# A change to a kernel

A Trainium2 kernel in Tile. Each change is traced through the code before it is run; then its result is given, and at the end why.

## The inputs

From the reference program:

~~~python
D_MODEL = 1024
BATCH = 1
SEQ = 128
DEPTH = 2
DEC_BATCH = 1
DEC_SEQ = 256
PAST_LEN = 128
GRID_W = 64
HA = 4
DK_A = 64
DV_A = 64
WA = HA * DK_A
HB = 4
DQK_B = 32
DV_B = 64
WB = HB * 2 * DQK_B
HC = 4
DK_C = 64
DV_C = 64
WC = HC * DK_C
HD = 4
DK_D = 64
DV_D = 64
WD = HD * DK_D
N_BRANCH = 4
BRANCH_W = 256
FFN_DIM = 2816
SHORT_CONV = 3
CHUNK = 64
Q_BLOCK = 128
ROPE_BASE = 10000.0
EPS = 1e-6
N_MOD = 9
IN_SIZES = (WA, WA, WA, WA, 2 * HA, 2 * HA,
            WB, WB, HB * DV_B,
            WC, WC, WC, WC, 2 * HC, 2 * HC,
            WD, WD, WD, WD,
            N_BRANCH * D_MODEL)
N_IN = sum(IN_SIZES)
kernel_name = 'hybrid_diffusion_trunk_step'
~~~

The reference program's inputs, by name, type and shape:

~~~text
x_prompt: float32 [1, 128, 1024]
x_sample: float32 [1, 256, 1024]
cache_diff_k: float32 [1, 2, 4, 128, 64]
cache_diff_v: float32 [1, 2, 4, 128, 64]
state_delta: float32 [1, 2, 2, 4, 64, 64]
state_mlstm_C: float32 [1, 2, 2, 4, 64, 64]
state_mlstm_n: float32 [1, 2, 2, 4, 64]
state_mlstm_m: float32 [1, 2, 2, 4]
state_ret: float32 [1, 2, 2, 4, 64, 64]
c: float32 [1, 1024]
c_ctx: float32 [1024]
w_ada: float32 [2, 1024, 9216]
b_ada: float32 [2, 9216]
norm_g: float32 [2, 3, 1024]
ffn_w_gate: float32 [2, 2, 1024, 2816]
ffn_w_up: float32 [2, 2, 1024, 2816]
ffn_w_down: float32 [2, 2, 2816, 1024]
w_in: float32 [2, 1024, 7968]
dn_conv_w: float32 [2, 3, 768]
dn_a_log: float32 [2, 2, 4]
dn_dt_bias: float32 [2, 2, 4]
dn_norm_g: float32 [2, 64]
da_qn_g: float32 [2, 32]
da_kn_g: float32 [2, 32]
da_lambda: float32 [2, 4, 32]
da_norm_g: float32 [2, 64]
ml_i_bias: float32 [2, 2, 4]
ml_f_bias: float32 [2, 2, 4]
ml_norm_g: float32 [2, 64]
ret_decay_logit: float32 [2, 2, 4]
ret_norm_g: float32 [2, 64]
w_branch: float32 [2, 4, 256, 1024]
w_out: float32 [2, 1024, 1024]
~~~

## The kernel

This version passes the check below. Parts that the changes do not touch are left out, as marked.

~~~python
import math
from contextlib import ExitStack, contextmanager
import concourse.bass as bass
import concourse.tile as tile
from concourse import mybir
F32 = mybir.dt.float32
F32R = mybir.dt.float32r
I32 = mybir.dt.int32
AF = mybir.ActivationFunctionType
ALU = mybir.AluOpType
AX = mybir.AxisListType.X
PSUM = bass.MemoryType.PSUM
DRAM = bass.MemoryType.DRAM
D = 1024
T = 384
TP = 128
KD = 8
FF = 2816
KF = 22
EPS = 1e-6
RANGES = ((0, 128), (128, 384))
C_AQ, C_AK, C_AV, C_AZ = 0, 256, 512, 768
# ... lines 23 to 27 left out
C_MERGE = 3872
K_ID, K_UF, K_UB, K_LF, K_LB, K_REL, K_PF, K_PB, K_SEL = [128 * i for i in range(9)]
# ... lines 30 to 35 stand in the diff
    i = np.arange(128)
    c = np.zeros((128, NCONST), np.float32)
    c[:, K_ID:K_ID + 128] = np.eye(128)
# ... lines 39 to 53 left out
    ar = ((t // 64).astype(f32)[:, None] * freqs).astype(f32)
    ac = ((t % 64).astype(f32)[:, None] * freqs).astype(f32)
    cos32 = np.concatenate([np.cos(ar), np.cos(ar), np.cos(ac), np.cos(ac)], 1)
    sin32 = np.concatenate([-np.sin(ar), np.sin(ar), -np.sin(ac), np.sin(ac)], 1)
    rope = np.stack([np.tile(cos32, (1, 8)), np.tile(sin32, (1, 8))], 1).astype(f32)
    rope = np.ascontiguousarray(rope.reshape(2, 128, 2, 256).transpose(1, 0, 2, 3))
# ... lines 60 to 65 stand in the diff
        self.I, self.O = ins, outs
        self.cst_ap, self.rope_ap = cst, rope
        self.es = ExitStack()
    def pool(self, name, bufs=1, space=None, **kw):
        if space is None:
            return self.tc.tile_pool(name=name, bufs=bufs, reuse_waits="tile", **kw)
        return self.tc.tile_pool(name=name, bufs=bufs, space=space, **kw)
    def open_base(self):
        e = self.es.enter_context
        self.const = e(self.pool("const"))
        self.wp = e(self.pool("wp"))
# ... lines 77 to 82 stand in the diff
    def mmps(self, n=T, name="mm"):
        return self.pm.tile([128, n], F32, tag="mm", name=name)
    def mxps(self, shape, name="mx"):
        return self.px.tile(shape, F32, tag="mx", name=name)
    def newton(self, out, src, scale, eps, n):
# ... lines 88 to 92 left out
        for _ in range(3):
# ... lines 94 to 96 left out
    def split_unit(self, src, shape):
        nc = self.nc
        hi = self.wp.tile(shape, F32R, tag="whi", name="whi", bufs=3)
        lo = self.wp.tile(shape, F32R, tag="wlo", name="wlo", bufs=3)
        nc.scalar.copy(hi, src)
        nc.vector.tensor_tensor(lo, src, hi.bitcast(F32), op=ALU.subtract)
        return hi, lo
    def load_raw(self, ap, shape):
        raw = self.wp.tile(shape, F32, tag="raw", name="raw", bufs=3)
        self.nc.sync.dma_start(raw, ap)
        return raw
    def wcols(self, w, c0, n=256):
        return self.load_raw(w[:, c0:c0 + n].rearrange("(k p) n -> p k n", p=128), [128, KD, n])
    def mm3(self, ps, w, x, start, stop):
        nc = self.nc
        nc.tensor.matmul(ps, w[0], x[0], start=start, stop=False)
        nc.tensor.matmul(ps, w[0], x[1], start=False, stop=False)
        nc.tensor.matmul(ps, w[1], x[0], start=False, stop=stop)
    def block(self, ps, w, x, nk=KD):
        for k in range(nk):
            self.mm3(ps, (w[0][:, k], w[1][:, k]), (x[0][:, k], x[1][:, k]), k == 0, k == nk - 1)
    def setup(self):
        nc, I = self.nc, self.I
        self.cst = self.const.tile([128, NCONST], F32, name="cst")
        nc.sync.dma_start(self.cst, self.cst_ap)
        self.xT = self.wp.tile([128, KD, T], F32, tag="xy", name="xT", bufs=1)
# ... lines 123 to 129 stand in the diff
            cp = self.mxps([128, 16])
            nc.tensor.transpose(cp, crow, self.k(K_ID)[0:16, 0:16])
            nc.scalar.activation(out=self.cond, in_=cp, func=AF.Silu)
            for l in range(2):
                rows = ip.tile([128, 128], F32, name=f"rows{l}")
                nc.scalar.dma_start(rows[R_G:R_G + 24], I["norm_g"][l].rearrange("n (k p) -> (n k) p", p=128))
                nc.scalar.dma_start(rows[R_B:R_B + 72], I["b_ada"][l].rearrange("(m p) -> m p", p=128))
                nc.scalar.dma_start(rows[R_CV:R_CV + 18], I["dn_conv_w"][l].rearrange("t (k p) -> (t k) p", p=128))
                for i, nm in enumerate(("dn_norm_g", "da_norm_g", "ml_norm_g", "ret_norm_g")):
                    nc.scalar.dma_start(
                        rows[R_NG + i:R_NG + i + 1].rearrange("o (r d) -> o r d", r=2),
                        I[nm][l:l + 1].unsqueeze(1).to_broadcast([1, 2, 64]),
# ... lines 142 to 152 left out
            for b in range(3):
                xr = ip.tile([128, D], F32, tag="xr", name="xr", bufs=2)
                nc.sync.dma_start(xr, I["x_prompt"][0] if b == 0 else I["x_sample"][0, 128 * (b - 1):128 * b])
                for hf in range(2):
                    tp = self.mxps([128, 4, 128])
                    for kk in range(4):
                        c0 = (hf * 4 + kk) * 128
                        nc.tensor.transpose(tp[:, kk], xr[:, c0:c0 + 128], self.k(K_ID))
                    nc.vector.tensor_copy(self.xT[:, 4 * hf:4 * hf + 4, 128 * b:128 * b + 128], tp)
    def ada_rows(self, l, mod, p):
        nc = self.nc
        cond = self.cond.rearrange("p (s k) -> p k s", s=2)
        row = p.tile([2, D], F32, tag="mrow", name="mrow", bufs=2)
        for hf in range(2):
            ps = self.pm.tile([2, 512], F32, tag="mm", name="arow")
            for j in range(2):
                raw = self.wcols(self.I["w_ada"][l], mod * D + 512 * hf + 256 * j)
                for kk in range(KD):
                    nc.tensor.matmul(ps[:, 256 * j:256 * j + 256], cond[:, kk], raw[:, kk],
                                     start=(kk == 0 and j == 0), stop=(kk == KD - 1 and j == 1))
            nc.scalar.copy(row[:, 512 * hf:512 * hf + 512], ps)
        tp = self.mxps([128, 8, 2])
        for kk in range(KD):
            nc.tensor.transpose(tp[:, kk], row[:, 128 * kk:128 * kk + 128], self.k(K_ID)[0:2, 0:2])
        b = self.prm[l][:, R_B + 8 * mod:R_B + 8 * mod + 8]
        nc.vector.tensor_tensor(self.mods[l][:, :, 8 * mod:8 * mod + 8].rearrange("p s k -> p k s"), tp,
                                b.unsqueeze(2).to_broadcast([128, 8, 2]), op=ALU.add)
    def ada(self, l, mod):
        nc = self.nc
        xa = self.wp.tile([128, 2, 32], F32, tag="xa", name="xa", bufs=2)
        for j in range(4):
            raw = self.wcols(self.I["w_ada"][l], mod * D + 256 * j)
            acc = [self.wp.tile([128, 256], F32, tag="acc", name="acc", bufs=4) for _ in range(2)]
# ... lines 186 to 190 left out
                t = self.wp.tile([128, 256], F32, tag="acc", name="acct", bufs=4)
# ... lines 192 to 194 left out
                tr = self.wp.tile([128, 256], F32, tag="acc", name="accr", bufs=4)
# ... lines 196 to 200 left out
        ps = self.mxps([128, 2, 8])
# ... lines 202 to 213 left out
    def sq_begin(self):
        self.sqacc = self.wp.tile([128, T], F32, tag="sqacc", name="sqacc", bufs=1)
        self.sqn = 0
# ... lines 217 to 234 left out
        ps = self.mxps([128, 3])
# ... lines 236 to 247 left out
            t = self.wp.tile([128, T], F32, tag="nt", name="nt", bufs=2)
# ... lines 249 to 257 left out
    def gates(self, l, n, f):
        g = self.small.tile([128, 2, 8], F32, tag="gt", name="gt")
        self.nc.vector.tensor_scalar_mul(g, self.mods[l][:, :, (3 * n + 2) * 8:(3 * n + 3) * 8], f)
        return g
    def resid(self, g, d, ps):
        nc = self.nc
        for s, (a, e) in enumerate(RANGES):
            nc.vector.scalar_tensor_tensor(
                self.xT[:, d, a:e], ps[:, a:e], g[:, s, d:d + 1], self.xT[:, d, a:e], op0=ALU.mult, op1=ALU.add
            )
        self.sq_add(d)
    def ffn(self, l, i, jobs):
        nc, I = self.nc, self.I
        g = None
# ... lines 272 to 320 stand in the diff
            w = self.split_unit(raw[:, :, 128 * m:128 * m + 128], [128, KD, 128])
            ps = self.mmps()
            self.block(ps, w, self.h)
            evac(m, ps)
    def proj_tm(self, l, c0, evac):
        raw = self.wcols(self.I["w_in"][l], c0)
        w = [self.split_unit(raw[:, 4 * m:4 * m + 4], [128, 4, 256]) for m in range(2)]
        for b in range(3):
            ps = self.mmps(256)
            for k in range(KD):
# ... lines 331 to 334 left out
                self.nc.tensor.matmul(ps, xl, hi, start=False, stop=(k == KD - 1))
            evac(b, ps)
    def proj_gates(self, l, raw=None):
        nc = self.nc
        raw = self.wp.tile([128, KD, 128], F32, tag="raw", name="raw", bufs=3)
        nc.vector.memset(raw, 0.0)
        wi = self.I["w_in"][l].rearrange("(k p) n -> p k n", p=128)
        for i, c0 in enumerate((C_BETA, C_ALPHA, C_CI, C_CF)):
            nc.sync.dma_start(raw[:, :, 32 * i:32 * i + 8], wi[:, :, c0:c0 + 8])
        w = self.split_unit(raw, [128, KD, 128])
        ps = self.mmps()
        self.block(ps, w, self.h)
# ... lines 347 to 356 stand in the diff
        nc.vector.tensor_tensor(ov, ov, r.unsqueeze(2).to_broadcast([128, 12, 64]), op=ALU.mult)
        gc = self.prm[l][:, R_NG + m:R_NG + m + 1] if gcol is None else gcol
        out = self.bp.tile([128, 2, T], F32, tag="br", name="br", bufs=4)
        for f in range(2):
            tp = self.mxps([128, T])
            for b in range(3):
                nc.tensor.transpose(tp[:, 128 * b:128 * b + 128], o[:, b, 128 * f:128 * f + 128], self.k(K_ID))
            if gate is None:
                nc.vector.tensor_scalar_mul(out[:, f], tp, gc)
            else:
                nc.vector.scalar_tensor_tensor(out[:, f], tp, gc, gate[:, f], op0=ALU.mult, op1=ALU.mult)
# ... lines 368 to 374 stand in the diff
    def log1p_exp_neg(self, out, e, shape):
        nc = self.nc
        z = self.small.tile(shape, F32, tag="lz%d" % len(shape), name="lz")
        q = self.small.tile(shape, F32, tag="lq%d" % len(shape), name="lq")
# ... lines 379 to 397 left out
    def gate_stage(self, l, keep, p):
        nc, I = self.nc, self.I
# ... lines 400 to 406 left out
        tp = self.mxps([128, 3, 128])
        for b in range(3):
            nc.tensor.transpose(tp[:, b], grow[:, 128 * b:128 * b + 128], self.k(K_ID))
        gt = p.tile([128, 3, 4, 8], F32, tag="gtok", name="gtok")
# ... lines 411 to 455 left out
        be = p.tile([36, 3], F32, tag="be", name="be")
# ... lines 457 to 467 left out
        mr = p.tile([36, T], F32, tag="mr", name="mr")
# ... lines 469 to 528 left out
    def mix_ret(self, l, p):
        nc, I = self.nc, self.I
# ... lines 531 to 562 left out
        self.proj_fm(l, C_DK, lambda m, ps: nc.scalar.mul(kT[:, m], ps, 0.125))
        self.proj_tm(l, C_DV, lambda b, ps: nc.scalar.copy(v[:, b], ps))
        self.proj_fm(l, C_DG, lambda m, ps: self.silu_gate(p, gate[:, m], ps))
        qx = p.tile([128, 2, 2, 2, 128], F32, name="rqx")
        for d in range(2):
            for a in range(2):
                nc.gpsimd.tensor_tensor(qx[:, d, a], qT[:, a, 128:T].rearrange("p (b t) -> p b t", b=2),
                                        qd[:, d, a].unsqueeze(1).to_broadcast([128, 2, 128]), op=ALU.mult)
        kx = {}
        def kscaled(b, ds):
            tp = self.mxps([128, 256])
# ... lines 574 to 580 stand in the diff
        def outer(b, d):
            ps = self.mxps([128, 2, 2, 64])
            for a in range(2):
                nc.tensor.matmul(fl(ps[:, a]), kx[b, d][:, 128 * a:128 * a + 128], v[:, b, 128 * a:128 * a + 128],
                                 start=(a == 0), stop=(a == 1))
# ... lines 586 to 592 stand in the diff
                    hs = slice(64 * r, 64 * r + 64)
                    ts = slice(128 * b, 128 * b + 128)
                    nc.tensor.matmul(ps[:, a], kT[hs, a, ts], qT[hs, a, ts], start=(a == 0), stop=(a == 1))
                nc.vector.tensor_tensor(at[:, r::2], ps, dm[:, 0, r::2], op=ALU.mult)
            ps = self.mxps([128, 256])
            first = True
            if state:
                for d in range(2):
                    for a in range(2):
                        nc.tensor.matmul(ps[:, 128 * a:128 * a + 128], qx[:, d, a, b - 1], fl(state[d][:, d, a]),
# ... lines 603 to 619 left out
        attend(2, (S1, S))
        attend(0, None)
# ... lines 622 to 628 stand in the diff
                nc.sync.dma_start(self.O["new_ret"][0, l, d].rearrange("(a r) k v -> r k a v", r=2)[r], t[hs])
        return self.finish(p, l, 3, o, gate)
    def mix_mlstm(self, l, p):
        nc, I = self.nc, self.I
        mb = p.tile([128, 2, 4, T], F32, name="mb")
        for d in range(2):
            nc.sync.dma_start(mb[:, d], self.scrM[d].unsqueeze(0).to_broadcast([128, 4, T]))
        sip = self.pair_rows(p, self.scrS, "sip")
        S = self.load_states(p, I["state_mlstm_C"][0, l], 65, "cs0", I["state_mlstm_n"][0, l])
# ... lines 638 to 657 left out
        for b in (1, 2, 0):
            for d in range(2):
                ts = slice(128 * b, 128 * b + 128)
                for h in range(4):
                    nc.vector.tensor_scalar(mb[:, d, h, ts], mb[:, d, h, ts], self.av[:, d, b, h:h + 1], 0.0,
                                            op0=ALU.subtract, op1=ALU.max)
                nc.scalar.activation(out=mb[:, d, :, ts], in_=mb[:, d, :, ts], func=AF.Exp, scale=-1.0)
                nc.gpsimd.tensor_tensor(mb[:, d, :, ts], mb[:, d, :, ts],
                                        self.k((K_UF, K_UB)[d]).unsqueeze(1).to_broadcast([128, 4, 128]), op=ALU.mult)
        kx = {}
        def kscaled(b, ds):
            tp = self.mxps([128, 256])
# ... lines 670 to 676 stand in the diff
        def outer(b, d):
            ps = self.mxps([128, 2, 2, 65])
            for a in range(2):
                nc.tensor.matmul(fl(ps[:, a]), kx[b, d][:, 128 * a:128 * a + 128], fl(v[:, b, 2 * a:2 * a + 2]),
# ... lines 681 to 696 left out
        def attend(b, state):
# ... lines 698 to 705 left out
            for d in range(2):
# ... lines 707 to 713 left out
                for h in range(4):
                    nc.tensor.matmul(ps[:, h], mb[:, d, h, ts], v[:, b, h], start=first, stop=(h == 3))
# ... lines 716 to 721 left out
                ov = o[:, b].rearrange("p (h d) -> p h d", h=4)
                db = dn.unsqueeze(2).to_broadcast([128, 4, 64])
# ... lines 724 to 730 stand in the diff
        attend(2, (S1, S))
        attend(0, None)
# ... lines 733 to 739 stand in the diff
                nc.sync.dma_start(self.O["new_mlstm_C"][0, l, d].rearrange("(a r) k v -> r k a v", r=2)[r], t[hs, :, 0:64])
                nc.sync.dma_start(self.O["new_mlstm_n"][0, l, d].rearrange("(a r) (k o) -> r k a o", r=2, o=1)[r],
                                  t[hs, :, 64:65])
        return self.finish(p, l, 2, o, gate)
    def mix_attn(self, l, p):
        nc, I = self.nc, self.I
        lam0 = 0.8 - 0.6 * math.exp(-0.3 * l)
# ... lines 747 to 749 left out
        nc.sync.dma_start(gn[:, 0], I["da_qn_g"][l:l + 1].to_broadcast([128, 32]))
# ... lines 751 to 768 left out
        self.proj_tm(l, C_BK, lambda b, ps: nc.scalar.copy(x[b][:, 1], ps))
        self.proj_tm(l, C_BV, lambda b, ps: nc.scalar.copy(v[:, b], ps))
# ... lines 771 to 774 left out
        tp = self.mxps([128, 2, 128])
        for a in range(2):
            nc.tensor.transpose(tp[:, a], fl(ck[:, 2 * a:2 * a + 2]), self.k(K_ID))
        nc.scalar.copy(kTs[:, :, 0:128], tp)
        ss = p.tile([128, 3, 16], F32, name="bss")
# ... lines 780 to 786 stand in the diff
            xg = xf.rearrange("p (g d) -> p g d", d=32)
            nc.vector.tensor_tensor(xg, xg, rr[:, b].unsqueeze(2).to_broadcast([128, 16, 32]), op=ALU.mult)
            for i in range(2):
                xi = x[b][:, i].rearrange("p (g d) -> p g d", d=32)
                nc.gpsimd.tensor_tensor(xi, xi, gn[:, i].unsqueeze(1).to_broadcast([128, 8, 32]), op=ALU.mult)
            if b == 0:
# ... lines 793 to 799 stand in the diff
                        x[b][:, i].rearrange("p (g a e) -> p g a e", a=2, e=8)[:, :, ::-1],
                        rope[:, b - 1, 1].rearrange("p (g a e) -> p g a e", a=2, e=8), op=ALU.mult)
                nc.gpsimd.tensor_tensor(x[b], x[b], rope[:, b - 1, 0].unsqueeze(1).to_broadcast([128, 2, 256]), op=ALU.mult)
                nc.gpsimd.tensor_tensor(x[b], x[b], t, op=ALU.add)
            tp = self.mxps([128, 4, 128])
            for i in range(4):
                nc.tensor.transpose(tp[:, i], xf[:, 128 * i:128 * i + 128], self.k(K_ID))
# ... lines 807 to 810 left out
        for b in (1, 2, 0):
            kb = (0,) if b == 0 else (3, 1, 2)
            n = 128 * len(kb)
            for h in range(4):
                a, r = h // 2, h % 2
                es, rs = [], self.small.tile([128, 2], F32, tag="bsum", name="bsum")
                for i in range(2):
                    hs = slice(64 * r + 32 * i, 64 * r + 32 * i + 32)
                    ps = self.mxps([128, n])
                    nc.tensor.matmul(ps, qT[hs, b, a], (kTp if b == 0 else kTs)[hs, a], start=True, stop=True,
                                     tile_position=(64 * r + 32 * i, 0))
# ... lines 822 to 828 stand in the diff
                nc.vector.tensor_tensor(rs[:, 1:2], rs[:, 1:2], nlam, op=ALU.mult)
                nc.vector.tensor_scalar_mul(es[1], es[1], rs[:, 1:2])
                nc.vector.scalar_tensor_tensor(es[0], es[0], rs[:, 0:1], es[1], op0=ALU.mult, op1=ALU.add)
# ... lines 832 to 880 stand in the diff
                nc.sync.dma_start(
                    W[:, d, b],
                    self.scrA[4 * d:4 * d + 4, 128 * b:128 * b + 128].unsqueeze(0).to_broadcast([128, 4, 128]))
# ... lines 884 to 889 left out
        for d in range(2):
            for b in range(3):
                nc.vector.tensor_tensor(kd[:, d, b], W[:, d, b, :, 127 if d == 0 else 0], self.cg(d, b), op=ALU.subtract)
# ... lines 893 to 895 left out
        for d in range(2):
# ... lines 897 to 903 stand in the diff
        self.newton(rr.rearrange("p b g -> p (b g)"), ss.rearrange("p b g -> p (b g)"), 1.0, EPS, 24)
        nc.vector.tensor_scalar_mul(rr[:, :, 0:4], rr[:, :, 0:4], 0.125)
        kq = p.tile([128, 3, 2, 2, 128], F32, name="akq")
        for b in range(3):
            g = qk[b].rearrange("p (g d) -> p g d", d=64)
            nc.vector.tensor_tensor(g, g, rr[:, b].unsqueeze(2).to_broadcast([128, 8, 64]), op=ALU.mult)
            tp = self.mxps([128, 2, 2, 128])
            for i in range(4):
                nc.tensor.transpose(tp[:, i % 2, 1 - i // 2], qk[b][:, 128 * i:128 * i + 128], self.k(K_ID))
            nc.scalar.copy(kq[:, b], tp)
# ... lines 914 to 925 left out
        for b in range(3):
            for r in range(2):
                ps = self.mxps([128, 2, 2, 128])
                hs = slice(64 * r, 64 * r + 64)
                for a in range(2):
                    nc.tensor.matmul(fl(ps[:, a]), kq[hs, b, a, 0], fl(kq[hs, b, a]), start=(a == 0), stop=(a == 1))
# ... lines 932 to 937 left out
        s1 = self.dr.tile([24, 4, 32, 32], F32, tag="scr1", name="scr1")
        s2 = self.dr.tile([24, 4, 32, 32], F32, tag="scr2", name="scr2")
        Zu = Z.rearrange("p d b h t -> p (d b h) t")
# ... lines 941 to 967 stand in the diff
            nc.sync.dma_start(R[qs, :, qs], s2[:, q].rearrange("u i j -> i u j"))
        R = R.rearrange("p (d b h) t -> p d b h t", d=2, b=3)
        for d in range(2):
            for b in range(3):
                nc.gpsimd.tensor_tensor(Z[:, d, b], Z[:, d, b],
                                        self.k((K_LF, K_LB)[d]).unsqueeze(1).to_broadcast([128, 4, 128]), op=ALU.mult)
                nc.gpsimd.tensor_tensor(W[:, d, b], W[:, d, b],
                                        self.k((K_UF, K_UB)[d]).unsqueeze(1).to_broadcast([128, 4, 128]), op=ALU.mult)
        S = self.load_states(p, I["state_delta"][0, l], 64, "as0")
# ... lines 977 to 979 left out
        seen = set()
# ... lines 981 to 988 stand in the diff
            for h in range(4):
                nc.tensor.matmul(gp[:, h], Z[:, d, b, h], R[:, d, b, h], start=(h == 0), stop=(h == 3))
            nc.scalar.copy(Z[:, d, b], gp)
            if state is not None:
                ps = self.mxps([128, 256])
                for a in range(2):
                    nc.tensor.matmul(ps[:, 128 * a:128 * a + 128], kq[:, b, a, 0], fl(state[:, d, a]),
                                     start=(a == 0), stop=(a == 1))
                nc.vector.tensor_tensor(h4(x0), h4(ps), eg[:, d, b].unsqueeze(2).to_broadcast([128, 4, 64]), op=ALU.mult)
                nc.vector.tensor_tensor(x, x, x0, op=ALU.subtract)
            ps = self.mxps([128, 256])
# ... lines 1000 to 1006 stand in the diff
                ps = self.mxps([128, 256])
# ... lines 1008 to 1014 stand in the diff
            if state is not None:
                for a in range(2):
                    nc.tensor.matmul(ps[:, 128 * a:128 * a + 128], qx[:, d, a, 128 * b - 128:128 * b], fl(state[:, d, a]),
# ... lines 1018 to 1025 left out
            else:
                nc.scalar.copy(o[:, b], ps)
# ... lines 1028 to 1034 stand in the diff
            for a in range(2):
                nc.tensor.matmul(fl(ps[:, a]), kx[:, 128 * a:128 * a + 128], x[:, 128 * a:128 * a + 128],
# ... lines 1037 to 1046 left out
        for d in range(2):
            step(2 - d, d, S1)
# ... lines 1049 to 1060 stand in the diff
        nc.scalar.copy(br[0], o)
        nc.vector.tensor_tensor(br[1], o, br[0].bitcast(F32), op=ALU.subtract)
        raws = [self.load_raw(I["w_branch"][l, m, :, 512 * i:512 * i + 512].rearrange("(k p) n -> p k n", p=128),
                              [128, 2, 512]) for i in range(2)]
        for j in range(4):
            rg = self.wcols(I["w_in"][l], C_MERGE + 1024 * m + 256 * j)
            if j % 2 == 0:
                wb = self.split_unit(raws[j // 2], [128, 2, 512])
            for q in range(2):
                d = 2 * j + q
                w = self.split_unit(rg[:, :, 128 * q:128 * q + 128], [128, KD, 128])
                ps = self.mmps(name="mg")
                self.block(ps, w, self.h)
                s = self.wp.tile([128, T], F32, tag="nt", name="mgs", bufs=2)
                nc.scalar.activation(out=s, in_=ps, func=AF.Tanh, scale=0.5)
                pb = self.mmps(name="pb")
                c = slice(128 * (d % 4), 128 * (d % 4) + 128)
                for kk in range(2):
                    self.mm3(pb, (wb[0][:, kk, c], wb[1][:, kk, c]), (br[0][:, kk], br[1][:, kk]), kk == 0, kk == 1)
# ... lines 1080 to 1083 left out
                    nc.gpsimd.tensor_tensor(y[:, d], y[:, d], s, op=ALU.add)
    def mixers(self, l):
# ... lines 1086 to 1106 stand in the diff
            hi = self.wp.tile([128, KD, T], F32R, tag="hhi", name="yhi", bufs=1)
            lo = self.wp.tile([128, KD, T], F32R, tag="hlo", name="ylo", bufs=1)
            for k in range(KD):
                nc.scalar.copy(hi[:, k], y[:, k])
                nc.vector.tensor_tensor(lo[:, k], y[:, k], hi[:, k].bitcast(F32), op=ALU.subtract)
            self.xT = self.wp.tile([128, KD, T], F32, tag="xy", name="xT", bufs=1)
            nc.sync.dma_start(self.xT, xs)
            self.sq_begin()
            for j in range(4):
                raw = self.wcols(self.I["w_out"][l], 256 * j)
                for q in range(2):
                    w = self.split_unit(raw[:, :, 128 * q:128 * q + 128], [128, KD, 128])
                    ps = self.mmps(name="wo")
                    self.block(ps, w, (hi, lo))
# ... lines 1121 to 1127 stand in the diff
                    tp = self.mxps([128, 4, 128])
                    for kk in range(4):
                        nc.tensor.transpose(tp[:, kk], self.xT[:, 4 * hf + kk, 128 * b:128 * b + 128], self.k(K_ID))
                    nc.scalar.copy(t[:, 512 * hf:512 * hf + 512], fl(tp))
                nc.sync.dma_start(self.O["yp"][0] if b == 0 else self.O["ys"][0, 128 * (b - 1):128 * b], t)
    def run(self):
        with self.es:
            self.open_base()
            self.setup()
# ... lines 1137 to 1145 stand in the diff
                    jobs = self.ada_jobs(0, range(2, 9))
                else:
                    jobs = self.ada_jobs(1, range(5, 9))
                self.ffn(l, 0, jobs)
# ... lines 1150 to 1152 left out
                self.ffn(l, 1, self.ada_jobs(1, range(5)) if l == 0 else iter(()))
            self.store()
_INS = ["x_prompt", "x_sample", "cache_diff_k", "cache_diff_v", "state_delta", "state_mlstm_C", "state_mlstm_n",
        "state_mlstm_m", "state_ret", "c", "c_ctx", "w_ada", "b_ada", "norm_g", "ffn_w_gate", "ffn_w_up",
# ... lines 1157 to 1179 left out
~~~

## The check

Each version is built for the chip and then run in the instruction-level simulator with its race detector on. The run must end, and the outputs must be finite and agree with the reference within bounds. A version can fail by a data race, a semaphore race, a deadlock, NaN or inf, wrong values, a read of memory that it has not written, or a refusal by the build. The simulator fills memory that was never written with NaN and refuses most reads of bytes that still belong to an earlier tile. Tile gives a tile its slot at its first write; tiles of one tag take their slots in the order in which the code first writes them, while other ready work may be reordered; a deadlock over slots is found when the kernel is built.

## Change 1, to the kernel above

~~~diff
--- before.py
+++ after.py
@@ -30,6 +30,7 @@
 K_KP = K_SEL + 512
 K_ONE = K_KP + 2
 NCONST = K_ONE + 2
+RING, NT1, NT2 = 1024 * 64, 8, 4
 R_G, R_B, R_CV, R_NG, R_RT, R_N = 0, 24, 96, 114, 118, 122
 def host_constants():
     import numpy as np
@@ -60,6 +61,15 @@
     return c, rope
 def fl(ap):
     return ap.rearrange("p a b -> p (a b)")
+class Ring:
+    def __init__(self, pool, size, temps):
+        self.r = pool.ring(size)
+        self.temps = temps
+    def tmp(self, shape, name):
+        k = 1 if math.prod(shape[1:]) <= 256 else 2
+        return self.temps.tile(shape, F32, tag=f"t{k}", name=name, bufs=(0, NT1, NT2)[k])
+    def tile(self, shape, dt, tag=None, name=None, bufs=None):
+        return self.r.tile(shape, dt, name=name)
 class Trunk:
     def __init__(self, tc, ins, outs, cst, rope):
         self.tc, self.nc = tc, tc.nc
@@ -77,6 +87,9 @@
         self.small = e(self.pool("small", bufs=2))
         self.pm = e(self.pool("pm", bufs=4, space=PSUM))
         self.px = e(self.pool("px", bufs=4, space=PSUM))
+        self.ring = Ring(e(self.pool("ring")), RING, e(self.pool("temps")))
+        self.bp = e(self.pool("bp"))
+        self.gp = e(self.pool("gp"))
         self.dr = e(self.tc.tile_pool(name="dr", bufs=2, space=DRAM))
     def k(self, off, n=128):
         return self.cst[:, off:off + n]
@@ -123,7 +136,8 @@
         self.prm = {}
         self.cond = self.const.tile([128, 16], F32, name="cond")
         self.mods = {}
-        with self.pool("ini", bufs=1) as ip:
+        ip = self.ring
+        if True:
             crow = ip.tile([16, 128], F32, name="crow")
             nc.scalar.dma_start(crow[0:8], I["c_ctx"].rearrange("(k p) -> k p", p=128))
             nc.scalar.dma_start(crow[8:16], I["c"].rearrange("o (k p) -> (o k) p", p=128))
@@ -272,49 +286,49 @@
         def hook(n):
             for _ in range(n):
                 next(jobs, None)
-        with self.pool("ffn", bufs=1) as fp:
-            hh = fp.tile([128, KF, T], F32R, name="hh")
-            hl = fp.tile([128, KF, T], F32R, name="hl")
-            for j in range(KF // 2):
-                rg = self.wcols(I["ffn_w_gate"][l, i], 256 * j)
-                ru = self.wcols(I["ffn_w_up"][l, i], 256 * j)
-                for m in range(2):
-                    f = 2 * j + m
-                    wg = self.split_unit(rg[:, :, 128 * m:128 * m + 128], [128, KD, 128])
-                    wu = self.split_unit(ru[:, :, 128 * m:128 * m + 128], [128, KD, 128])
-                    pg = self.mmps(name="pg")
-                    self.block(pg, wg, self.h)
-                    pu = self.mmps(name="pu")
-                    self.block(pu, wu, self.h)
-                    sg = fp.tile([128, T], F32, tag="sg", name="sg", bufs=2)
-                    nc.scalar.activation(out=sg, in_=pg, func=AF.Silu)
-                    nc.vector.tensor_tensor(sg, sg, pu, op=ALU.mult)
-                    nc.scalar.copy(hh[:, f], sg)
-                    nc.vector.tensor_tensor(hl[:, f], sg, hh[:, f].bitcast(F32), op=ALU.subtract)
-                hook(2)
-            self.sq_begin()
-            g = self.gates(l, 2 * i, 0.5)
-            for dg in range(2):
-                acc = [self.mmps(name="pd") for _ in range(4)]
-                f = 0
-                while f < KF:
-                    nf = min(4, KF - f)
-                    raw = self.load_raw(
-                        I["ffn_w_down"][l, i, 128 * f:128 * (f + nf), 512 * dg:512 * dg + 512].rearrange(
-                            "(k p) n -> p k n", p=128), [128, nf, 512])
-                    for q in range(0, nf, 2):
-                        w = self.split_unit(raw[:, q:q + 2], [128, 2, 512])
-                        for r in range(2):
-                            ff = f + q + r
-                            for d in range(4):
-                                self.mm3(acc[d], (w[0][:, r, 128 * d:128 * d + 128], w[1][:, r, 128 * d:128 * d + 128]),
-                                         (hh[:, ff], hl[:, ff]), ff == 0, ff == KF - 1)
-                    f += nf
-                    hook(1)
-                for d in range(4):
-                    self.resid(g, 4 * dg + d, acc[d])
-            for _ in jobs:
-                pass
+        hh, hl = [], []
+        for j in range(KF // 2):
+            rg = self.wcols(I["ffn_w_gate"][l, i], 256 * j)
+            ru = self.wcols(I["ffn_w_up"][l, i], 256 * j)
+            for m in range(2):
+                f = 2 * j + m
+                wg = self.split_unit(rg[:, :, 128 * m:128 * m + 128], [128, KD, 128])
+                wu = self.split_unit(ru[:, :, 128 * m:128 * m + 128], [128, KD, 128])
+                pg = self.mmps(name="pg")
+                self.block(pg, wg, self.h)
+                pu = self.mmps(name="pu")
+                self.block(pu, wu, self.h)
+                sg = self.wp.tile([128, T], F32, tag="nt", name="sg", bufs=2)
+                nc.scalar.activation(out=sg, in_=pg, func=AF.Silu)
+                nc.vector.tensor_tensor(sg, sg, pu, op=ALU.mult)
+                hh.append(self.ring.tile([128, T], F32R, name="hh"))
+                hl.append(self.ring.tile([128, T], F32R, name="hl"))
+                nc.scalar.copy(hh[f], sg)
+                nc.vector.tensor_tensor(hl[f], sg, hh[f].bitcast(F32), op=ALU.subtract)
+            hook(2)
+        self.sq_begin()
+        g = self.gates(l, 2 * i, 0.5)
+        for dg in range(2):
+            acc = [self.mmps(name="pd") for _ in range(4)]
+            f = 0
+            while f < KF:
+                nf = min(4, KF - f)
+                raw = self.load_raw(
+                    I["ffn_w_down"][l, i, 128 * f:128 * (f + nf), 512 * dg:512 * dg + 512].rearrange(
+                        "(k p) n -> p k n", p=128), [128, nf, 512])
+                for q in range(0, nf, 2):
+                    w = self.split_unit(raw[:, q:q + 2], [128, 2, 512])
+                    for r in range(2):
+                        ff = f + q + r
+                        for d in range(4):
+                            self.mm3(acc[d], (w[0][:, r, 128 * d:128 * d + 128], w[1][:, r, 128 * d:128 * d + 128]),
+                                     (hh[ff], hl[ff]), ff == 0, ff == KF - 1)
+                f += nf
+                hook(1)
+            for d in range(4):
+                self.resid(g, 4 * dg + d, acc[d])
+        for _ in jobs:
+            pass
     def proj_fm(self, l, c0, evac):
         raw = self.wcols(self.I["w_in"][l], c0)
         for m in range(2):
@@ -347,10 +361,11 @@
         return ps
     def finish(self, p, l, m, o, gate, gcol=None):
         nc = self.nc
-        sq = p.tile([128, 3, 256], F32, tag="s3", name="sq")
-        nc.scalar.activation(out=sq, in_=o, func=AF.Square)
         ss = self.small.tile([128, 12], F32, tag="fss", name="fss")
-        nc.vector.tensor_reduce(ss, sq.rearrange("p b (h d) -> p (b h) d", d=64), axis=AX, op=ALU.add)
+        for b in range(3):
+            sq = p.tmp([128, 256], "sq")
+            nc.scalar.activation(out=sq, in_=o[:, b], func=AF.Square)
+            nc.vector.tensor_reduce(ss[:, 4 * b:4 * b + 4], sq.rearrange("p (h d) -> p h d", d=64), axis=AX, op=ALU.add)
         r = self.small.tile([128, 12], F32, tag="fr", name="fr")
         self.newton(r, ss, 1.0 / 64, EPS, 12)
         ov = o.rearrange("p b (h d) -> p (b h) d", d=64)
@@ -368,7 +383,7 @@
         return out
     def silu_gate(self, p, dst, ps):
         nc = self.nc
-        t = p.tile([128, T], F32, tag="s3", name="sgt")
+        t = p.tmp([128, T], "sgt")
         nc.scalar.activation(out=t, in_=ps, func=AF.Tanh, scale=0.5)
         nc.scalar.mul(dst, ps, 0.5)
         nc.vector.scalar_tensor_tensor(dst, t, 1.0, dst, op0=ALU.add, op1=ALU.mult)
@@ -574,7 +589,7 @@
             for a in range(2):
                 nc.tensor.transpose(tp[:, 128 * a:128 * a + 128], kT[:, a, 128 * b:128 * b + 128], self.k(K_ID))
             for d in ds:
-                t = p.tile([128, 256], F32, tag="kx", name="kx", bufs=2)
+                t = p.tmp([128, 256], "kx")
                 nc.vector.tensor_tensor(t.rearrange("p (h d) -> p h d", h=4), tp.rearrange("p (h d) -> p h d", h=4),
                                         kd[:, d].unsqueeze(2).to_broadcast([128, 4, 64]), op=ALU.mult)
                 kx[b, d] = t
@@ -586,7 +601,7 @@
             return ps
         o = p.tile([128, 3, 256], F32, name="ro")
         def attend(b, state):
-            at = p.tile([128, 4, 128], F32, tag="rat", name="rat", bufs=1)
+            at = p.tmp([128, 4, 128], "rat")
             for r in range(2):
                 ps = self.mxps([128, 2, 128])
                 for a in range(2):
@@ -622,7 +637,7 @@
         kscaled(0, (0, 1))
         for d in range(2):
             ps = outer(0, d)
-            t = p.tile([128, 2, 64], F32, tag="rso", name="rso", bufs=2)
+            t = p.tmp([128, 2, 64], "rso")
             for r in range(2):
                 hs = slice(64 * r, 64 * r + 64)
                 nc.vector.tensor_copy(t[hs], ps[hs, :, r])
@@ -670,7 +685,7 @@
             for a in range(2):
                 nc.tensor.transpose(tp[:, 128 * a:128 * a + 128], kT[:, a, 128 * b:128 * b + 128], self.k(K_ID))
             for d in ds:
-                t = p.tile([128, 256], F32, tag="ckx", name="ckx", bufs=2)
+                t = p.tmp([128, 256], "ckx")
                 nc.vector.tensor_tensor(t.rearrange("p (h d) -> p h d", h=4), tp.rearrange("p (h d) -> p h d", h=4),
                                         wks[:, d, b].unsqueeze(2).to_broadcast([128, 4, 64]), op=ALU.mult)
                 kx[b, d] = t
@@ -724,7 +739,7 @@
                 if d == 0:
                     nc.vector.tensor_tensor(ov, ps[:, :, 0:64], db, op=ALU.mult)
                 else:
-                    t = p.tile([128, 4, 64], F32, tag="cot", name="cot", bufs=2)
+                    t = p.tmp([128, 4, 64], "cot")
                     nc.vector.tensor_tensor(t, ps[:, :, 0:64], db, op=ALU.mult)
                     nc.gpsimd.tensor_tensor(ov, ov, t, op=ALU.add)
         attend(1, (S, S1))
@@ -733,7 +748,7 @@
         kscaled(0, (0, 1))
         for d in range(2):
             ps = outer(0, d)
-            t = p.tile([128, 2, 65], F32, tag="cso", name="cso", bufs=2)
+            t = p.tmp([128, 2, 65], "cso")
             for r in range(2):
                 hs = slice(64 * r, 64 * r + 64)
                 nc.vector.tensor_copy(t[hs], ps[hs, :, r])
@@ -780,7 +795,7 @@
         rr = p.tile([128, 3, 16], F32, name="brr")
         for b in (1, 2, 0):
             xf = fl(x[b])
-            sq = p.tile([128, 512], F32, tag="bsq", name="bsq", bufs=1)
+            sq = p.tmp([128, 512], "bsq")
             nc.scalar.activation(out=sq, in_=xf, func=AF.Square)
             nc.vector.tensor_reduce(ss[:, b], sq.rearrange("p (g d) -> p g d", d=32), axis=AX, op=ALU.add)
             self.newton(rr[:, b], ss[:, b], 1.0 / 32, EPS, 16)
@@ -793,7 +808,7 @@
                 nc.sync.dma_start(self.O["new_diff_k"][0, l].rearrange("h t d -> t h d"),
                                   x[0][:, 1].rearrange("p (h d) -> p h d", h=4))
             else:
-                t = p.tile([128, 2, 256], F32, tag="brt", name="brt", bufs=1)
+                t = p.tmp([128, 2, 256], "brt")
                 for i in range(2):
                     nc.vector.tensor_tensor(
                         t[:, i].rearrange("p (g a e) -> p g a e", a=2, e=8),
@@ -822,7 +837,7 @@
                     mx = self.small.tile([128, 1], F32, tag="bmx", name="bmx")
                     nc.vector.tensor_reduce(mx, ps, axis=AX, op=ALU.max)
                     nc.vector.tensor_scalar_mul(mx, mx, -scale)
-                    e = p.tile([128, n], F32, tag=f"be{i}", name="be", bufs=2)
+                    e = p.tmp([128, n], "be")
                     nc.scalar.activation(out=e, in_=ps, func=AF.Exp, bias=mx, scale=scale, accum_out=rs[:, i:i + 1])
                     es.append(e)
                 nc.vector.reciprocal(rs, rs)
@@ -832,49 +847,48 @@
                 tp = self.mxps([128, len(kb), 128])
                 for i in range(len(kb)):
                     nc.tensor.transpose(tp[:, i], es[0][:, 128 * i:128 * i + 128], self.k(K_ID))
-                pT = p.tile([128, len(kb), 128], F32, tag="bpT", name="bpT", bufs=2)
+                pT = p.tmp([128, len(kb), 128], "bpT")
                 nc.scalar.copy(pT, tp)
                 op = self.mxps([128, 64])
                 for i, kk in enumerate(kb):
                     nc.tensor.matmul(op, pT[:, i], v[:, kk, 64 * h:64 * h + 64], start=(i == 0), stop=(i == len(kb) - 1))
                 nc.scalar.copy(o[:, b, 64 * h:64 * h + 64], op)
         return self.finish(p, l, 1, o, None, gcol)
-    def mix_delta(self, l, p, es):
+    def mix_delta(self, l, p):
         nc, I = self.nc, self.I
-        z = p.tile([128, 2, T], F32, name="az")
+        z = self.bp.tile([128, 2, T], F32, name="az", bufs=1)
         cw = self.prm[l][:, R_CV:R_CV + 18].rearrange("p (t f) -> p t f", t=3)
-        qk = [p.tile([128, 512], F32, name=f"aqk{b}") for b in range(3)]
-        v = p.tile([128, 3, 256], F32, name="av_")
-        with self.pool("aconv", bufs=1) as cp:
-            ys = {}
-            def conv(f, ps):
-                x = cp.tile([128, 388], F32, tag="ax", name="ax", bufs=3)
-                nc.gpsimd.memset(x[:, 0:1], 0.0)
-                nc.gpsimd.memset(x[:, 129:131], 0.0)
-                nc.gpsimd.memset(x[:, 387:388], 0.0)
-                nc.scalar.copy(x[:, 1:129], ps[:, 0:128])
-                nc.scalar.copy(x[:, 131:387], ps[:, 128:T])
-                y = cp.tile([128, 386], F32, tag="ay", name="ay", bufs=6)
-                nc.vector.tensor_scalar_mul(y, x[:, 0:386], cw[:, 0, f:f + 1])
-                nc.vector.scalar_tensor_tensor(y, x[:, 1:387], cw[:, 1, f:f + 1], y, op0=ALU.mult, op1=ALU.add)
-                nc.vector.scalar_tensor_tensor(y, x[:, 2:388], cw[:, 2, f:f + 1], y, op0=ALU.mult, op1=ALU.add)
-                nc.scalar.activation(out=y, in_=y, func=AF.Silu)
-                ys[f] = y
-            self.proj_fm(l, C_AQ, lambda m, ps: conv(m, ps))
-            self.proj_fm(l, C_AK, lambda m, ps: conv(2 + m, ps))
-            self.proj_fm(l, C_AV, lambda m, ps: conv(4 + m, ps))
-            self.proj_fm(l, C_AZ, lambda m, ps: self.silu_gate(p, z[:, m], ps))
-            for b in range(3):
-                c0 = 0 if b == 0 else 130 + 128 * (b - 1)
-                tp = self.mxps([128, 4, 128])
-                for f in range(4):
-                    nc.tensor.transpose(tp[:, f], ys[f][:, c0:c0 + 128], self.k(K_ID))
-                nc.scalar.copy(qk[b], fl(tp))
-                tp = self.mxps([128, 2, 128])
-                for f in range(2):
-                    nc.tensor.transpose(tp[:, f], ys[4 + f][:, c0:c0 + 128], self.k(K_ID))
-                nc.scalar.copy(v[:, b], fl(tp))
-        p = es.enter_context(self.pool("ma2"))
+        qk = [self.bp.tile([128, 512], F32, name=f"aqk{b}", bufs=1) for b in range(3)]
+        v = self.bp.tile([128, 3, 256], F32, name="av_", bufs=1)
+        ys = {}
+        def conv(f, ps):
+            x = p.tile([128, 388], F32, tag="ax", name="ax", bufs=3)
+            nc.gpsimd.memset(x[:, 0:1], 0.0)
+            nc.gpsimd.memset(x[:, 129:131], 0.0)
+            nc.gpsimd.memset(x[:, 387:388], 0.0)
+            nc.scalar.copy(x[:, 1:129], ps[:, 0:128])
+            nc.scalar.copy(x[:, 131:387], ps[:, 128:T])
+            y = p.tile([128, 386], F32, tag="ay", name="ay", bufs=6)
+            nc.vector.tensor_scalar_mul(y, x[:, 0:386], cw[:, 0, f:f + 1])
+            nc.vector.scalar_tensor_tensor(y, x[:, 1:387], cw[:, 1, f:f + 1], y, op0=ALU.mult, op1=ALU.add)
+            nc.vector.scalar_tensor_tensor(y, x[:, 2:388], cw[:, 2, f:f + 1], y, op0=ALU.mult, op1=ALU.add)
+            nc.scalar.activation(out=y, in_=y, func=AF.Silu)
+            ys[f] = y
+        self.proj_fm(l, C_AQ, lambda m, ps: conv(m, ps))
+        self.proj_fm(l, C_AK, lambda m, ps: conv(2 + m, ps))
+        self.proj_fm(l, C_AV, lambda m, ps: conv(4 + m, ps))
+        self.proj_fm(l, C_AZ, lambda m, ps: self.silu_gate(p, z[:, m], ps))
+        for b in range(3):
+            c0 = 0 if b == 0 else 130 + 128 * (b - 1)
+            tp = self.mxps([128, 4, 128])
+            for f in range(4):
+                nc.tensor.transpose(tp[:, f], ys[f][:, c0:c0 + 128], self.k(K_ID))
+            nc.scalar.copy(qk[b], fl(tp))
+            tp = self.mxps([128, 2, 128])
+            for f in range(2):
+                nc.tensor.transpose(tp[:, f], ys[4 + f][:, c0:c0 + 128], self.k(K_ID))
+            nc.scalar.copy(v[:, b], fl(tp))
+        yield
         W = p.tile([128, 2, 3, 4, 128], F32, name="aW")
         for d in range(2):
             for b in range(3):
@@ -897,7 +911,7 @@
             nc.vector.tensor_tensor(eg[:, d], eg[:, d], self.beta[:, :, 4 * d:4 * d + 4], op=ALU.mult)
         ss = p.tile([128, 3, 8], F32, name="ass")
         for b in range(3):
-            sq = p.tile([128, 512], F32, tag="asq", name="asq", bufs=1)
+            sq = p.tmp([128, 512], "asq")
             nc.scalar.activation(out=sq, in_=qk[b], func=AF.Square)
             nc.vector.tensor_reduce(ss[:, b], sq.rearrange("p (g d) -> p g d", d=64), axis=AX, op=ALU.add)
         rr = p.tile([128, 3, 8], F32, name="arr")
@@ -941,27 +955,23 @@
         for q in range(4):
             qs = slice(32 * q, 32 * q + 32)
             nc.sync.dma_start(s1[:, q].rearrange("u i j -> i u j"), Zu[qs, :, qs])
-        with self.pool("inv") as ip:
-            M = ip.tile([112, 32, 32], F32, name="aM")
-            X = ip.tile([112, 32, 32], F32, name="aX")
-            P = ip.tile([112, 32, 32], F32, name="aP")
-            nc.gpsimd.memset(M, 0.0)
-            nc.gpsimd.memset(X, 0.0)
-            nc.gpsimd.memset(X.rearrange("p a b -> p (a b)")[:, ::33], 1.0)
-            nc.sync.dma_start(M[0:48], s1[0:12].rearrange("u q i j -> (u q) i j"))
-            nc.sync.dma_start(P[64:112], s1[12:24].rearrange("u q i j -> (u q) i j"))
-            nc.vector.tensor_copy(M[64:112], P[64:112].rearrange("p i j -> p j i"))
-            Pf = P.rearrange("p a b -> p (a b)")
-            for r in range(1, 32):
-                pr = Pf[:, 0:r * r].rearrange("p (c k) -> p c k", c=r)
-                nc.vector.tensor_tensor(pr, X[:, 0:r, 0:r].rearrange("p k c -> p c k"),
-                                        M[:, r, 0:r].unsqueeze(1).to_broadcast([112, r, r]), op=ALU.mult)
-                nc.vector.tensor_reduce(X[:, r, 0:r], pr, axis=AX, op=ALU.add, negate=True)
-            nc.vector.tensor_copy(M[0:48], X[0:48].rearrange("p i j -> p j i"))
-            nc.sync.dma_start(s2[0:12].rearrange("u q i j -> (u q) i j"), M[0:48])
-            nc.sync.dma_start(s2[12:24].rearrange("u q i j -> (u q) i j"), X[64:112])
-        rp = es.enter_context(self.pool("ar"))
-        R = rp.tile([128, 24, 128], F32, name="aR")
+        R = p.tile([128, 24, 128], F32, name="aR")
+        M, X, P = (fl(R)[0:112, 1024 * i:1024 * i + 1024].rearrange("p (a b) -> p a b", a=32) for i in range(3))
+        nc.gpsimd.memset(M, 0.0)
+        nc.gpsimd.memset(X, 0.0)
+        nc.gpsimd.memset(X.rearrange("p a b -> p (a b)")[:, ::33], 1.0)
+        nc.sync.dma_start(M[0:48], s1[0:12].rearrange("u q i j -> (u q) i j"))
+        nc.sync.dma_start(P[64:112], s1[12:24].rearrange("u q i j -> (u q) i j"))
+        nc.vector.tensor_copy(M[64:112], P[64:112].rearrange("p i j -> p j i"))
+        Pf = P.rearrange("p a b -> p (a b)")
+        for r in range(1, 32):
+            pr = Pf[:, 0:r * r].rearrange("p (c k) -> p c k", c=r)
+            nc.vector.tensor_tensor(pr, X[:, 0:r, 0:r].rearrange("p k c -> p c k"),
+                                    M[:, r, 0:r].unsqueeze(1).to_broadcast([112, r, r]), op=ALU.mult)
+            nc.vector.tensor_reduce(X[:, r, 0:r], pr, axis=AX, op=ALU.add, negate=True)
+        nc.vector.tensor_copy(M[0:48], X[0:48].rearrange("p i j -> p j i"))
+        nc.sync.dma_start(s2[0:12].rearrange("u q i j -> (u q) i j"), M[0:48])
+        nc.sync.dma_start(s2[12:24].rearrange("u q i j -> (u q) i j"), X[64:112])
         nc.gpsimd.memset(R, 0.0)
         for q in range(4):
             qs = slice(32 * q, 32 * q + 32)
@@ -981,8 +991,8 @@
         def h4(ap):
             return ap.rearrange("p (h d) -> p h d", h=4)
         def step(b, d, state):
-            x0 = p.tile([128, 256], F32, tag="ax0", name="ax0", bufs=2)
-            x = p.tile([128, 256], F32, tag="axx", name="axx", bufs=2)
+            x0 = p.tmp([128, 256], "ax0")
+            x = p.tmp([128, 256], "axx")
             nc.vector.tensor_tensor(h4(x), h4(v[:, b]),
                                     self.beta[:, b, 4 * d:4 * d + 4].unsqueeze(2).to_broadcast([128, 4, 64]), op=ALU.mult)
             gp = self.mxps([128, 4, 128])
@@ -1000,7 +1010,7 @@
             for h in range(4):
                 nc.tensor.matmul(ps[:, 64 * h:64 * h + 64], R[:, d, b, h], x[:, 64 * h:64 * h + 64],
                                  start=(h == 0), stop=(h == 3))
-            x0 = p.tile([128, 256], F32, tag="ax0", name="ax0", bufs=2)
+            x0 = p.tmp([128, 256], "ax0")
             nc.scalar.copy(x0, ps)
             x = x0
             for _ in range(3):
@@ -1008,7 +1018,7 @@
                 for h in range(4):
                     nc.tensor.matmul(ps[:, 64 * h:64 * h + 64], Z[:, d, b, h], x[:, 64 * h:64 * h + 64],
                                      start=(h == 0), stop=(h == 3))
-                x = p.tile([128, 256], F32, tag="axx", name="axx", bufs=2)
+                x = p.tmp([128, 256], "axx")
                 nc.vector.tensor_tensor(x, x0, ps, op=ALU.subtract)
             ps = self.mxps([128, 256])
             first = True
@@ -1028,7 +1038,7 @@
                 seen.add(b)
             return x
         def update(b, d, x):
-            kx = p.tile([128, 256], F32, tag="akx", name="akx", bufs=2)
+            kx = p.tmp([128, 256], "akx")
             nc.vector.tensor_tensor(h4(kx), h4(qk[b][:, 256:512]), kd[:, d, b].unsqueeze(2).to_broadcast([128, 4, 64]),
                                     op=ALU.mult)
             ps = self.mxps([128, 2, 2, 64])
@@ -1049,12 +1059,12 @@
         for d in range(2):
             x = step(0, d, None)
             ps = update(0, d, x)
-            t = p.tile([128, 2, 64], F32, tag="aso", name="aso", bufs=2)
+            t = p.tmp([128, 2, 64], "aso")
             for r in range(2):
                 hs = slice(64 * r, 64 * r + 64)
                 nc.vector.tensor_copy(t[hs], ps[hs, :, r])
                 nc.sync.dma_start(self.O["new_delta"][0, l, d].rearrange("(a r) k v -> r k a v", r=2)[r], t[hs])
-        return self.finish(p, l, 0, o, z)
+        yield self.finish(p, l, 0, o, z)
     def merge(self, l, m, o, y, first):
         nc, I = self.nc, self.I
         br = [self.bp.tile([128, 2, T], F32R, tag=f"br{i}", name="brs", bufs=1) for i in range(2)]
@@ -1086,21 +1096,18 @@
         nc = self.nc
         with ExitStack() as es:
             e = es.enter_context
-            self.bp = e(self.pool("bp"))
-            gp = e(self.pool("gp"))
             xs = self.dr.tile([128, KD, T], F32, tag="xs", name="xs", bufs=1)
             nc.sync.dma_start(xs, self.xT)
             y = self.wp.tile([128, KD, T], F32, tag="xy", name="y", bufs=1)
-            with self.pool("gt") as p:
-                self.gate_stage(l, gp, p)
+            p = self.ring
+            self.gate_stage(l, self.gp, p)
             br = {}
-            with self.pool("mr") as p, self.pool("mc") as p2:
-                br[3] = self.mix_ret(l, p)
-                br[2] = self.mix_mlstm(l, p2)
-            with self.pool("mb") as p:
-                br[1] = self.mix_attn(l, p)
-            with self.pool("ma") as p, ExitStack() as es2:
-                br[0] = self.mix_delta(l, p, es2)
+            br[3] = self.mix_ret(l, p)
+            br[2] = self.mix_mlstm(l, p)
+            A = self.mix_delta(l, p)
+            next(A)
+            br[1] = self.mix_attn(l, p)
+            br[0] = next(A)
             for i, m in enumerate((3, 2, 1, 0)):
                 self.merge(l, m, br[m], y, i == 0)
             g = self.gates(l, 1, 0.5)
@@ -1121,7 +1128,8 @@
                     self.resid(g, 2 * j + q, ps)
     def store(self):
         nc = self.nc
-        with self.pool("fin", bufs=2) as fp:
+        fp = self.ring
+        if True:
             for b in range(3):
                 t = fp.tile([128, D], F32, tag="fo", name="fo")
                 for hf in range(2):
@@ -1137,9 +1145,8 @@
             self.sq_begin()
             for k in range(KD):
                 self.sq_add(k)
-            with self.pool("ar0") as p:
-                for m in range(2):
-                    self.ada_rows(0, m, p)
+            for m in range(2):
+                self.ada_rows(0, m, self.ring)
             for l in range(2):
                 self.norm(l, 0)
                 if l == 0:
~~~

### Trace

1. The diff in order.
- Constants: `RING, NT1, NT2 = 1024 * 64, 8, 4`.
- New class `Ring`: `tile` goes to `pool.ring(size)` and drops `tag` and `bufs`. `tmp` uses tags t1 (8 slots) and t2 (4 slots) of pool `temps`.
- `open_base`: pools `ring`, `temps`, `bp` and `gp` now stay open for the whole kernel.
- `setup`, `store`, `ada_rows`: tiles come from the ring instead of `ini`, `fin` and `ar0`.
- `ffn`: two [128, 22, 384] tiles become 44 ring tiles [128, 384]. `sg` moves to tag `nt`.
- `finish`: squares are taken per b into t1. `silu_gate` uses t2.
- `mix_ret`, `mix_mlstm`, `mix_attn`: kx, rat, rso, cot, cso, bsq, brt, be and bpT become t1/t2.
- `mix_delta`: it becomes a generator. az, aqk0..2 and av_ move to `bp`. M, X and P become slices of R. The ax0, axx, akx, asq and aso tiles become temps.
- `mixers`: one ring serves all the mixers, and the delta convolution runs before attention.

2. Generator protocol. `next(A)` runs the projections up to the bare `yield`. `br[0] = next(A)` receives `yield self.finish(p, l, 0, o, z)`. Values read after the first yield (`z`, `qk`, `v`) are locals of the suspended frame. `z`, `qk` and `v` sit in `bp` with bufs=1, outside the ring, so attention does not displace them. The next layer writes new tiles of those tags after the old readers have been traced. This closes.

3. R aliasing. `fl(R)` has 24*128 = 3072 columns, and the slices are 0:1024, 1024:2048 and 2048:3072 on partitions 0 to 111. Each is 32*32. P[0:48] is never loaded, while M[0:48] and P[64:112] are.
- In the loop, `pr` is written over all 112 rows before `tensor_reduce` reads it, and X and M are memset in full. P's unwritten rows are therefore not read.
- `nc.vector.tensor_copy(M[64:112], P[64:112]...)` starts at partition 64 on both sides.
- `nc.gpsimd.memset(R, 0.0)` follows the two s2 stores that read M and X. It is the same tile, so Tile records write-after-read and waits for them. The later R loads depend on s2 and on the memset. This closes by tracked dependencies.

4. Temps, t1. In the delta `step`, x0, x, a second x0, then three x tiles are taken, which is six t1 tiles, and `update` adds kx.
- The first x is last read by the R matmul before the second x0 is written. The returned x is last read in `update`.
- Eight slots rotate over at most about three live tiles. This holds.

5. Temps, t2. In attention, n = 384 gives k = 2. Per head the tiles are es[0], es[1] and pT, against four slots.
- The next head's es[0] can take the fourth slot, and its es[1] reuses a slot whose readers are already issued. No reader comes after its replacement in program order.
- `brt` and `bsq` are 512 elements, 2048 B. `cso` is 130 elements and goes to t1. Nothing waits in a circle here.

6. `finish`: `sq` is [128, 256]. `ss[:, 4*b:4*b+4]` is filled for b = 0, 1 and 2, which covers all twelve columns before `newton`. The reduce input is 4 groups of 64. Values are unchanged.

7. `ffn`: `sg` shares `nt` (1536 B, two slots) with `nt` and `mgs`. It is read by `hl[f]`'s subtract and then free. The columns and flags of `mm3` are unchanged.

8. Does the ring hold the FFN tiles? One tile is 384*4 = 1536 B. For f = 0, 1, ..., 21 there are two each, so 44*1536 = 67584 B. The ring has 1024*64 = 65536 B, which is 42.67 tiles.
- hh[0] is read at ff = 0 of dg = 0 and again at dg = 1. The dg = 1 accumulators need the four `mm` banks that dg = 0 holds until ff = 21, which reads hh[21] and hl[21].
- hh[21], the 43rd tile, needs space that is freed only after hh[0]'s last read. That read comes after hh[21] is used. This is a cycle over slots, on every order.

9. Does everything fit in SBUF at once? Every pool is now open together, so the bytes per partition are summed.
- `wp`, printed tags: whi 3*4096 = 12288; wlo 12288; raw 3*8192 = 24576; xy 12288; hhi 12288; hlo 12288; acc 4*1024 = 4096; xa 2*256 = 512; sqacc 1536; nt 2*1536 = 3072. The sum is 95232.
- `ring`: 65536.
- `temps`: 8*1024 + 4*2048 = 16384.
- `bp`: br 4*3072 = 12288; br0 and br1 6144; az 3072; aqk 3*2048 = 6144; av_ 3072. The sum is 30720.
- `const`: NCONST = 1024 + 512 + 2 + 2 = 1540, so `cst` is 6160.
- Total: 95232 + 65536 + 16384 + 30720 + 6160 = 214032.

10. The limit. The Trainium skill's SBUF page gives 224 KiB active per partition less 16 KiB of DMA descriptor scratch, about 208 KiB, or 212992 B. The printed tiles alone exceed it by 1040 B. `gp`, `small`, `cond`, `prm` and `mods` come on top, and their sizes are partly in left-out lines. They can only add.
- Before the change, the FFN phase held 95232 + 6160 + 67584 + 3072 = 172048 B plus small parts. The mixer pools were opened and closed in turn, and `bp` did not coexist with the FFN. The passing version is therefore consistent with this limit.

11. Could tags avoid coexisting? `wp`, `ring`, `temps` and `bp` are all entered on `self.es` in `open_base` and close only at the end. So no byte is shared between pools. The sum stands unless the usable size exceeds 208 KiB.

12. Weighing. Two faults are certain from printed lines: the pools do not fit (step 9), and the ring is 2048 B too small for hh and hl (step 8). The pools must be placed before FFN instructions can claim ring space, so the refusal for space is expected first. If the builder allowed more than 208 KiB, or checked slots first, the ring deadlock would show instead. The forecast is a build refusal for lack of space, with the deadlock as the close second.

Verdict before the run: the build refuses it (chance of passing: 3 in 100).

### Result

The version deadlocked.

~~~text
DeadlockException: Deadlock detected!
Tile gb_3828 (needed by I-3831, InstDMACopy from kernel.py::421) is waiting for a slot of tag 'ring_76_57' of pool 'ring' (bufs=1); live tiles on the bytes of that tag's free slots: hh_511, hl_512.
Tile al_3830 (needed by I-3834, InstDMACopy from kernel.py::421) is waiting for a slot of tag 'ring_76_58' of pool 'ring' (bufs=1); live tiles on the bytes of that tag's free slots: hl_512.
Tile pk_3881 (needed by I-3882, InstMemset from kernel.py::456) is waiting for a slot of tag 'ring_76_61' of pool 'ring' (bufs=1); live tiles on the bytes of that tag's free slots: hh_661, hl_512.
Tile lp_3883 (needed by I-3884, InstMemset from kernel.py::458) is waiting for a slot of tag 'ring_76_62' of pool 'ring' (bufs=1); live tiles on the bytes of that tag's free slots: hh_661.
Tile m0_3909 (needed by I-3910, InstMemset from kernel.py::480) is waiting for a slot of tag 'ring_76_66' of pool 'ring' (bufs=1); live tiles on the bytes of that tag's free slots: hh_726.
Tile mr_3913 (needed by I-3916, InstMemset from kernel.py::486) is waiting for a slot of tag 'ring_76_67' of pool 'ring' (bufs=1); live tiles on the bytes of that tag's free slots: hh_726, hl_727.
Tile mp_3914 (needed by I-3917, InstMemset from kernel.py::487) is waiting for a slot of tag 'ring_76_68' of pool 'ring' (bufs=1); live tiles on the bytes of that tag's free slots: hl_727.
Tile lg_3949 (needed by I-3951, InstTensorCopy from kernel.py::548) is waiting for a slot of tag 'ring_76_71' of pool 'ring' (bufs=1); live tiles on the bytes of that tag's free slots: hh_875.
Tile rs0_3999 (needed by I-4000, InstMemset from kernel.py::534) is waiting for a slot of tag 'ring_76_76' of pool 'ring' (bufs=1); live tiles on the bytes of that tag's free slots: hh_1056, hl_1057.
Tile rs1_4005 (needed by I-4006, InstMemset from kernel.py::572) is waiting for a slot of tag 'ring_76_77' of pool 'ring' (bufs=1); live tiles on the bytes of that tag's free slots: hh_1121, hl_1057.
[cut]
~~~

## Trying a fix

Step 8 found it: `hh_511`, `hl_512` and later FFN tiles stay live, so `gb_3828` waits on them; the wait of `hh[21]` likely stands past the cut. A repair can find FFN room without more SBUF: `br0` and `br1` of `bp` idle there and fit two f.

~~~diff
--- before.py
+++ after.py
@@ -302,6 +302,11 @@
                 nc.scalar.activation(out=sg, in_=pg, func=AF.Silu)
                 nc.vector.tensor_tensor(sg, sg, pu, op=ALU.mult)
-                hh.append(self.ring.tile([128, T], F32R, name="hh"))
-                hl.append(self.ring.tile([128, T], F32R, name="hl"))
+                if f < KF - 2:
+                    hh.append(self.ring.tile([128, T], F32R, name="hh"))
+                    hl.append(self.ring.tile([128, T], F32R, name="hl"))
+                elif f == KF - 2:
+                    hb = [self.bp.tile([128, 2, T], F32R, tag=f"br{t}", name="hb", bufs=1) for t in range(2)]
+                    hh.extend([hb[0][:, 0], hb[0][:, 1]])
+                    hl.extend([hb[1][:, 0], hb[1][:, 1]])
                 nc.scalar.copy(hh[f], sg)
                 nc.vector.tensor_tensor(hl[f], sg, hh[f].bitcast(F32), op=ALU.subtract)
~~~

Forty ring tiles take 61440 B, and a gap at the wrap below 1536 B still leaves them inside 65536 B. The `bp` slots change hands only between `merge` and `ffn`, in program order, so no new circle arises. The pool total stays the same. Two risks remain: the space sum of step 9, and the delta mixer, whose `aW`, `aR` and likely `Z` take 12288 B each and may leave a large gap at the wrap. Chance of passing: 60 in 100.

The patched version passed the check.

The pass confirms that forty ring tiles, with f = 20 and 21 in `bp`, end the deadlock. The size of `Z` was a guess at left-out lines. "only between `merge` and `ffn`" is false: the slots also pass from one `merge` to the next and from one `ffn` to the next. The patch cures the fault for the check, though four tiles leave the ring and share slots with `merge`; it was not run on a chip.

## Why change 1 failed

A slot is free only after its tile's last use, here its last reader; this is Tile's slot rule. It decides the case because dg = 1 reads the early tiles again, after f = 21 has been used. Before change 1, the `ffn` pool held `hh` and `hl` as two full tiles of 22 slices, so no slice waited for the bytes of another.

On a chip. The build stops while the instructions are being ordered, so no program exists and nothing reaches a chip.

The trace in hindsight. Step 8 had the cause and the right numbers. Steps 9 to 12 then ranked a space refusal above it. The sum of 214032 B recounts correctly, but step 10 took "about 208 KiB, or 212992 B" as the builder's limit, and step 12 called the overrun "certain".

The patched version leaves every printed pool size as it was, and it still built. So either the builder's limit is above that approximate figure, or the printed sizes do not add up in the builder as step 9 has them. No printed line states the limit, and an overrun of 1040 B against a figure given as approximate could not carry "certain".

The ring shortage rested on printed sizes alone and should have ranked first. Step 12's claim that the pools are placed before ring space is claimed was also unsupported: no printed line states that order.

To carry over. When per-phase tiles move into one shared ring, add up at least all the tiles that must be live together, plus a possible tail at the wrap, and compare with the ring's size. Rank an exact shortage inside the ring above a small overrun of an approximate SBUF limit.
